# A change to a kernel

A Trainium2 kernel in Tile for eight cores. Each change is traced through the code before it is run; then its result is given, and at the end why.

## The inputs

From the reference program:

~~~python
D_MODEL = 1024
BATCH = 1
SEQ = 2048
DEPTH = 1
HEAD_DIM = 64
N_Q_HEADS = 8
N_KV_HEADS = 2
GROUP = N_Q_HEADS // N_KV_HEADS
ATTN_WIDTH = N_Q_HEADS * HEAD_DIM
KV_WIDTH = N_KV_HEADS * HEAD_DIM
WINDOW = 128
BLOCK = 128
ROT_DIM = HEAD_DIM // 4
ROPE_THETA = 500000.0
CONV_WIDTH = D_MODEL - ATTN_WIDTH
CONV_K = 3
MIX_WIDTH = ATTN_WIDTH + CONV_WIDTH
IN_SPLITS = [ATTN_WIDTH, KV_WIDTH, KV_WIDTH, ATTN_WIDTH,
             CONV_WIDTH, CONV_WIDTH, CONV_WIDTH, CONV_WIDTH]
IN_WIDTH = sum(IN_SPLITS)
EPS = 1e-5
kernel_name = "hybrid_swa_sink_shortconv_block"
_drawn_inputs = setup_float32
def setup_float32(seed: int = 0) -> dict:
    key = jax.random.key(0)
    ks = jax.random.split(key, 8)
    f32 = jnp.float32
    x = jax.random.normal(ks[0], (BATCH, SEQ, D_MODEL), f32)
    norm_g = 1.0 + 0.02 * jax.random.normal(ks[1], (D_MODEL,), f32)
    w_in = jax.random.normal(ks[2], (D_MODEL, IN_WIDTH), f32) * D_MODEL ** -0.5
    sinks = 0.5 * jax.random.normal(ks[3], (N_Q_HEADS,), f32)
    conv_w = jax.random.normal(ks[4], (CONV_K, CONV_WIDTH), f32) * CONV_K ** -0.5
    w_out = jax.random.normal(ks[5], (MIX_WIDTH, D_MODEL), f32) * MIX_WIDTH ** -0.5
    final_g = 1.0 + 0.02 * jax.random.normal(ks[6], (D_MODEL,), f32)
    return {"x": x, "norm_g": norm_g, "w_in": w_in, "sinks": sinks,
            "conv_w": conv_w, "w_out": w_out, "final_g": final_g}
def setup_float32(seed=0):
    import zlib
    import numpy as np
    out = dict(_drawn_inputs(seed))
    spreads = {}
    factors = {'norm_g': 3.397, 'sinks': 64.0, 'final_g': 7.503}
    for name, (base, spread) in spreads.items():
        noise = np.random.default_rng([zlib.crc32(name.encode()), seed]).standard_normal(out[name].shape)
        drawn = base * np.exp(spread * noise) if base else spread * noise
        out[name] = __import__('jax').numpy.asarray(drawn.astype(out[name].dtype))
    for name, factor in factors.items():
        out[name] = (out[name] * factor).astype(out[name].dtype)
    return out
def setup_inputs():
    return {k: jnp.asarray(v).astype(jnp.bfloat16) for k, v in setup_float32(0).items()}
~~~

## The kernel

This version passes the check below.

~~~python
import numpy as np
import ml_dtypes
from contextlib import ExitStack
from concourse import bass, mybir
from concourse.libnrt import PhysicalAddress, logical_to_physical_core_id
from concourse.replica_groups import get_dma_mask_from_physical
BF = mybir.dt.bfloat16
F32 = mybir.dt.float32
ALU = mybir.AluOpType
ACT = mybir.ActivationFunctionType
ET = mybir.EngineType
SEQ, D, NCORE = 2048, 1024, 8
TOK = SEQ // NCORE
KC = D // 128
QC, KCOL, VC, GA, BG, CG, HI, GC = 0, 512, 640, 768, 1280, 1792, 2304, 2816
EPS = 1e-5
NEG = -1e30
def input_shard_spec():
    return {"x": (None, ("core_a", "core_b", "hbm"), None)}
def _tables():
    freq = 500000.0 ** (-np.arange(0, 16, 2, dtype=np.float32) / 16.0)
    rope = np.zeros((NCORE, 128, 2, TOK), np.float32)
    mask = np.zeros((NCORE, 128, 2, 256), np.float32)
    flag = np.ones((NCORE, 128, 1), np.float32)
    flag[0] = 0.0
    qi = np.arange(128)[:, None]
    kj = np.arange(256)[None, :]
    band = (kj > qi) & (kj <= qi + 128)
    for c in range(NCORE):
        pos = (c * TOK + np.arange(TOK)).astype(np.float32)
        ang = pos[None, :] * freq[:, None].astype(np.float32)
        rope[c, :, 0, :] = 1.0
        for h in range(2):
            rope[c, h * 64 : h * 64 + 8, 0] = np.cos(ang)
            rope[c, h * 64 + 8 : h * 64 + 16, 0] = np.cos(ang)
            rope[c, h * 64 : h * 64 + 8, 1] = -np.sin(ang)
            rope[c, h * 64 + 8 : h * 64 + 16, 1] = np.sin(ang)
        for t in range(2):
            ok = band & ((kj >= 128) if (c == 0 and t == 0) else True)
            mask[c, :, t, :] = np.where(ok, 0.0, NEG)
    pairs = np.zeros((128, 2, 128), np.float32)
    for i, n in enumerate((64, 32)):
        pairs[:, i, :] = np.arange(128)[:, None] % n == np.arange(128)[None, :] % n
    sel = np.zeros((16, 4, 128), np.float32)
    for j in range(4):
        for p in range(128):
            h = 2 * j + p // 64
            sel[h, j, p] = sel[8 + h, j, p] = 0.5
    return rope, mask, flag, pairs, sel
def _phys(rank_base, rank):
    return logical_to_physical_core_id(rank_base + rank)
def _route(arm, dst_rank, engines=16):
    base = arm.logical - arm.logical % 8
    dst = _phys(base, dst_rank)
    mask = get_dma_mask_from_physical(int(arm) % 128, dst)
    bits = [b for b in range(16) if mask >> b & 1][:engines]
    pa = PhysicalAddress.from_phys(dst, node_id=arm.node_id_4)
    return dict(pid=pa.pnc, routing_id=pa.rid, dma_engine_mask=sum(1 << b for b in bits))
def _sent_by(arm, src_rank):
    base = arm.logical - arm.logical % 8
    full = bin(get_dma_mask_from_physical(_phys(base, src_rank), int(arm) % 128)).count("1")
    return min(full, 8) if src_rank in FAR else full
NEAR, FAR = (0, 1, 2, 3), (4, 5, 6, 7)
def kernel(tc, ins, outs):
    nc = tc.nc
    x, w_in, w_out = ins["x"], ins["w_in"], ins["w_out"]
    norm_g, sinks, conv_w, final_g = ins["norm_g"], ins["sinks"], ins["conv_w"], ins["final_g"]
    xr = x.rearrange("o s d -> (o s) d")
    outr = outs[0].rearrange("o s d -> (o s) d")
    bf = ml_dtypes.bfloat16
    rope_np, mask_np, flag_np, pair_np, sel_np = _tables()
    rope_d = nc.inline_tensor(rope_np.astype(bf), name="ropetab")
    mask_d = nc.inline_tensor(mask_np.astype(bf), name="masktab")
    flag_d = nc.inline_tensor(flag_np, name="flagtab")
    pair_d = nc.inline_tensor(pair_np, name="pairtab")
    sel_d = nc.inline_tensor(sel_np.astype(bf), name="seltab")
    with ExitStack() as st:
        cst = st.enter_context(tc.tile_pool(name="cst", bufs=1))
        wk = st.enter_context(tc.tile_pool(name="wk", bufs=2))
        ps = st.enter_context(tc.tile_pool(name="ps", bufs=8, space=bass.MemoryType.PSUM))
        def bank(dt=F32):
            return ps.tile([128, 512 if dt == F32 else 1024], dt, name="bank", tag="bank")
        recv1 = cst.tile([128, NCORE, D], BF, name="recv1")
        recv0 = cst.tile([128, NCORE, D], BF, name="recv0")
        HB = cst.tile([128, 3, 128], BF, name="HB")
        UH = cst.tile([128, 4, 2], BF, name="UH")
        cc = st.enter_context(
            tc.collective(
                replica_groups=[list(range(8))],
                shared_outs=[recv1[:], recv0[:], HB[:], UH[:]],
                sems=10,
            )
        )
        S_KV, S_U = cc.sems[0], cc.sems[1]
        S_NEAR, S_FAR = cc.sems[2:6], cc.sems[6:10]
        ident = cst.tile([128, 128], BF, name="ident")
        nc.gpsimd.memset(ident[:], 1.0)
        nc.gpsimd.affine_select(
            out=ident[:], in_=ident[:], compare_op=ALU.is_equal, fill=0.0, base=0, pattern=[[-1, 128]],
            channel_multiplier=1,
        )
        pid = nc.gpsimd.partition_id()
        xs = [cst.tile([128, D], BF, name=f"x{t}") for t in range(2)]
        small = cst.tile([8, 128], BF, name="small")
        smallw = cst.tile([12, 128], BF, name="smallw")
        nc.scalar.dma_start(out=small[:], in_=norm_g.rearrange("(k p) -> k p", p=128))
        nc.sync.dma_start(out=xs[1][:], in_=xr[128:256, :])
        nc.sync.dma_start(out=xs[0][:], in_=xr[0:128, :])
        win = cst.tile([128, KC, 3328], BF, name="win")
        wv = w_in.rearrange("(k p) c -> p k c", p=128)
        flight = []
        def paced(i, depth):
            if len(flight) >= depth:
                tc.add_manual_dep(
                    i.ins, flight[-depth].ins.name,
                    mybir.DependencyInfo(mybir.DependencyClass.Sync, mybir.DependencyReason.DATA),
                    reason="pace",
                )
            flight.append(i)
        def load_w(c0, n, depth=3):
            paced(nc.sync.dma_start(out=win[:, :, c0 : c0 + n], in_=wv[:, :, c0 : c0 + n]), depth)
        load_w(KCOL, 256)
        rope = cst.tile([128, 2, TOK], BF, name="rope")
        nc.gpsimd.dma_start(out=rope[:], in_=rope_d[bass.ds(pid, 1)].rearrange("c p a f -> (c p) a f"))
        mask = cst.tile([128, 2, 256], BF, name="mask")
        nc.gpsimd.dma_start(out=mask[:], in_=mask_d[bass.ds(pid, 1)].rearrange("c p a f -> (c p) a f"))
        flag = cst.tile([128, 1], F32, name="flag")
        nc.gpsimd.dma_start(out=flag[:], in_=flag_d[bass.ds(pid, 1), :, :].rearrange("c p f -> (c p) f"))
        load_w(QC, 256)
        load_w(QC + 256, 256)
        load_w(GA, 256)
        snk = cst.tile([128, 8], BF, name="snk")
        nc.sync.dma_start(out=snk[:], in_=sinks.rearrange("(o h) -> o h", o=1).partition_broadcast(128))
        nc.sync.dma_start(out=smallw[:], in_=conv_w.rearrange("j (t p) -> (j t) p", p=128))
        load_w(GA + 256, 256)
        for half in range(2):
            for base in (CG, HI):
                load_w(base + 256 * half, 256)
        sel = cst.tile([16, 4, 128], BF, name="sel")
        nc.sync.dma_start(out=sel[:], in_=sel_d[:, :, :])
        for half in range(2):
            for base in (GC, BG):
                load_w(base + 256 * half, 256)
        gfin = cst.tile([128, D], BF, name="gfin")
        gfin2 = cst.tile([128, 512], BF, name="gfin2")
        gfin4 = cst.tile([128, 256], BF, name="gfin4")
        pairm = cst.tile([128, 2, 128], F32, name="pairm")
        wout = cst.tile([128, KC, D], BF, name="wout")
        for hf in range(4):
            paced(nc.sync.dma_start(
                out=wout[:, 2 * hf : 2 * hf + 2, :],
                in_=w_out[256 * hf : 256 * hf + 256, :].rearrange("(t p) c -> p t c", p=128),
            ), 4)
        gf = final_g.rearrange("(o h) -> o h", o=1)
        nc.sync.dma_start(out=gfin[:], in_=gf.partition_broadcast(128))
        for n, g in ((2, gfin2), (4, gfin4)):
            w, p = D // n, 128 // n
            for c in range(n):
                nc.sync.dma_start(out=g[c * p : c * p + p, :], in_=gf[:, c * w : c * w + w].partition_broadcast(p))
        nc.sync.dma_start(out=pairm[:], in_=pair_d[:, :, :])
        mhalf = cst.tile([128, 1], F32, name="mhalf")
        nc.gpsimd.memset(mhalf[:], -0.5)
        epsc = cst.tile([128, 1], F32, name="epsc")
        nc.gpsimd.memset(epsc[:], EPS)
        warm = cst.tile([128, 512], BF, name="warm")
        nc.vector.memset(warm[:], 0.0)
        ones = cst.tile([128, 128], F32, name="ones")
        nc.vector.memset(ones[:], 1.0)
        tiny = cst.tile([128, 1], F32, name="tiny")
        mixT = cst.tile([128, KC, TOK], BF, name="mixT")
        xgT = cst.tile([128, KC, TOK], BF, name="xgT")
        xnT = cst.tile([128, KC, TOK], BF, name="xnT")
        KV = cst.tile([128, 2, 3, 128], BF, name="KV")
        qT = cst.tile([128, 4, TOK], BF, name="qT")
        sg = cst.tile([128, 4, TOK], BF, name="sg")
        U = cst.tile([128, 4, 2 + TOK], BF, name="U")
        Y = cst.tile([128, 4, TOK], BF, name="Y")
        us = cst.tile([128, 4, 2], BF, name="us")
        pcol = cst.tile([128, 20], F32, name="pcol")
        nsnk = cst.tile([128, 8], F32, name="nsnk")
        psnk = cst.tile([128, 8], F32, name="psnk")
        msq = cst.tile([128, 2], F32, name="msq")
        rin = cst.tile([128, 2], F32, name="rin")
        nrin = cst.tile([128, 2], F32, name="nrin")
        rb = cst.tile([128, TOK], F32, name="rb")
        st.enter_context(tc.manual_schedule(engines={ET.PE, ET.DVE, ET.Activation}))
        def dummy(n):
            for _ in range(n):
                wb = bank()
                nc.tensor.matmul(wb[:], lhsT=warm[:, 0:128], rhs=warm[:], start=True, stop=True)
        nc.scalar.activation(tiny[:], ones[:, 0:1], ACT.Exp)
        dummy(5)
        tp0 = bank(BF)
        nc.tensor.transpose(tp0[:, 0:8], small[:], ident[0:8, 0:8])
        nc.vector.tensor_copy(pcol[:, 0:8], tp0[:, 0:8])
        tps = {}
        for t in (1, 0):
            tps[t] = bank(BF)
            for k in range(KC):
                nc.tensor.transpose(tps[t][:, k * 128 : (k + 1) * 128], xs[t][:, k * 128 : (k + 1) * 128], ident[:])
        dummy(2)
        for t in (1, 0):
            junk = wk.tile([128, D], BF, name="junk", tag="junk", bufs=2)
            nc.scalar.activation(junk[:], xs[t][:], ACT.Square, scale=1.0 / 32, accum_out=msq[:, t : t + 1])
            nc.gpsimd.tensor_tensor(msq[:, t : t + 1], msq[:, t : t + 1], epsc[:], ALU.add)
            nc.gpsimd.tensor_tensor(rin[:, t : t + 1], msq[:, t : t + 1], mhalf[:], ALU.pow)
        for t in (1, 0):
            nd = 8 if t == 1 else 5
            nc.vector.tensor_tensor(
                xgT[:, 0:nd, t * 128 : (t + 1) * 128],
                tps[t][:, 0 : nd * 128].rearrange("p (k c) -> p k c", k=nd),
                pcol[:, 0:nd].unsqueeze(2).to_broadcast([128, nd, 128]),
                ALU.mult,
            )
            for k in range(nd, 8):
                nc.scalar.activation(
                    xgT[:, k, t * 128 : (t + 1) * 128], tps[t][:, k * 128 : (k + 1) * 128], ACT.Copy,
                    scale=pcol[:, k : k + 1],
                )
        def proj(o, c0, t0=0, t1=TOK, src=xnT):
            for k in range(KC):
                nc.tensor.matmul(
                    o, lhsT=win[:, k, c0 : c0 + 128], rhs=src[:, k, t0:t1], start=(k == 0), stop=(k == KC - 1)
                )
        shuf = [(i ^ 8) if i < 16 else i for i in range(32)]
        def rotate(raw, nj):
            n = nj * TOK
            sh = wk.tile([128, 512], BF, name="sh", tag="sh", bufs=2)
            nc.vector.stream_shuffle(sh[:, 0:n], raw[:, 0:n], shuf)
            v = lambda a: a[:, 0:n].rearrange("p (j t) -> p j t", j=nj)
            tb = lambda i: rope[:, i : i + 1, :].to_broadcast([128, nj, TOK])
            nc.vector.tensor_tensor(v(sh), v(sh), tb(1), ALU.mult)
            nc.vector.tensor_tensor(v(raw), v(raw), tb(0), ALU.mult)
            return sh
        def raw_tile():
            return wk.tile([128, 512], BF, name="raw", tag="raw", bufs=2)
        kp, vp, rp = bank(), bank(), bank()
        proj(kp[:, 0:TOK], KCOL, src=xgT)
        for t in (1, 0):
            dg = wk.tile([128, 128], F32, name="dg")
            nc.scalar.activation(dg[:], ident[:], ACT.Copy, scale=rin[:, t : t + 1])
            nc.tensor.matmul(rp[:, t * 128 : (t + 1) * 128], lhsT=ones[:], rhs=dg[:], start=True, stop=True)
        nc.scalar.copy(rb[:], rp[:, 0:TOK])
        for t in (1, 0):
            for k in range(KC):
                nc.tensor.matmul(
                    vp[:, t * 128 : (t + 1) * 128],
                    lhsT=xgT[:, k, t * 128 : (t + 1) * 128],
                    rhs=win[:, k, VC : VC + 128],
                    start=(k == 0),
                    stop=(k == KC - 1),
                )
            nc.scalar.activation(
                KV[:, t, 2, :], vp[:, t * 128 : (t + 1) * 128], ACT.Copy, scale=rin[:, t : t + 1]
            )
        nc.gpsimd.tensor_tensor(
            xnT[:, 6:8, :], xgT[:, 6:8, :], rb[:].unsqueeze(1).to_broadcast([128, 2, TOK]), ALU.mult
        )
        raw = raw_tile()
        nc.vector.tensor_tensor(raw[:, 0:TOK], kp[:, 0:TOK], rb[:], ALU.mult)
        sh = rotate(raw, 1)
        for z in range(2):
            p = slice(z * 64, z * 64 + 64)
            nc.vector.tensor_tensor(
                KV[p, :, z, :],
                raw[p, 0:TOK].rearrange("p (t c) -> p t c", t=2),
                sh[p, 0:TOK].rearrange("p (t c) -> p t c", t=2),
                ALU.add,
            )
        for z in range(2):
            p, o = slice(z * 64, z * 64 + 64), slice(64 - z * 64, 128 - z * 64)
            nc.vector.tensor_copy(KV[o, :, z, :], KV[p, :, z, :])
        for arm in tc.SwitchCoreId([ET.Pool]):
            cc.remote_dma(HB[:], KV[:, 1], remote_sem=S_KV, **_route(arm, (arm.logical + 1) % 8, 8))
        cc.wait_inc(S_KV, 8, acquire=[HB[:]])
        nc.vector.tensor_scalar(nrin[:], rin[:], -1.0, None, ALU.mult)
        for h in range(2):
            ks = slice(3 * h, 3 * h + 3)
            nc.vector.tensor_tensor(
                xnT[:, ks, :], xgT[:, ks, :], rb[:].unsqueeze(1).to_broadcast([128, 3, TOK]), ALU.mult
            )
        qraw = []
        for g in range(2):
            qp = bank()
            for i in range(2):
                proj(qp[:, i * TOK : (i + 1) * TOK], QC + (2 * g + i) * 128, src=xgT)
            raw = raw_tile()
            nc.scalar.activation(raw[:], qp[:], ACT.Copy, scale=0.125)
            sh = rotate(raw, 2)
            nc.vector.tensor_tensor(
                qT[:, 2 * g : 2 * g + 2, :].rearrange("p j t -> p (j t)"), raw[:], sh[:], ALU.add
            )
        tpw = bank(BF)
        nc.tensor.transpose(tpw[:, 0:12], smallw[:], ident[0:12, 0:12])
        nc.vector.tensor_scalar(pcol[:, 8:20], tpw[:, 0:12], 0.5, None, ALU.mult)
        nc.vector.tensor_scalar(nsnk[:], snk[:], -1.0, None, ALU.mult)
        nc.vector.tensor_copy(psnk[:], snk[:])
        def gate_attn(g):
            gp = bank()
            for i in range(2):
                proj(gp[:, i * TOK : (i + 1) * TOK], GA + (2 * g + i) * 128)
            th = wk.tile([128, 512], BF, name="th", tag="th", bufs=2)
            nc.scalar.activation(th[:], gp[:], ACT.Tanh, scale=0.5)
            nc.vector.scalar_tensor_tensor(
                sg[:, 2 * g : 2 * g + 2, :].rearrange("p j t -> p (j t)"), th[:], 1.0, gp[:], ALU.add, ALU.mult
            )
        class Att:
            pass
        att = []
        for t in range(2):
            a = Att()
            a.sb = {}
            a.PT = {}
            a.rmax = cst.tile([128, 8], F32, name=f"rmax{t}")
            a.nm = cst.tile([128, 8], F32, name=f"nm{t}")
            a.es = cst.tile([128, 8], F32, name=f"es{t}")
            a.den = cst.tile([128, 8], F32, name=f"den{t}")
            a.rden = cst.tile([128, 8], F32, name=f"rden{t}")
            a.rr = cst.tile([128, 16], BF, name=f"rr{t}")
            a.rT = cst.tile([16, 128], BF, name=f"rT{t}")
            a.sm = cst.tile([128, 8, 256], F32, name=f"sm{t}")
            a.P = cst.tile([128, 8, 256], BF, name=f"P{t}")
            a.PT = cst.tile([128, 2, 2, 4, 128], BF, name=f"PT{t}")
            a.sgb = cst.tile([128, 4, 128], BF, name=f"sgb{t}")
            att.append(a)
        def scores_mm(t, g):
            sb = att[t].sb[g] = [bank() for z in range(2)]
            for i in range(2):
                for z in range(2):
                    p = slice(z * 64, z * 64 + 64)
                    q = qT[p, 2 * g + i, t * 128 : (t + 1) * 128]
                    o = sb[z][:, i * 256 : i * 256 + 256]
                    if t == 1:
                        nc.tensor.matmul(
                            o.rearrange("p (b s) -> p b s", b=2), lhsT=q, rhs=KV[p, :, g, :], start=True, stop=True
                        )
                    else:
                        nc.tensor.matmul(o[:, 0:128], lhsT=q, rhs=HB[p, g, :], start=True, stop=True)
                        nc.tensor.matmul(o[:, 128:256], lhsT=q, rhs=KV[p, 0, g, :], start=True, stop=True)
        def scores_max(t, g):
            a = att[t]
            for z in range(2):
                for i in range(2):
                    h = 4 * g + 2 * i + z
                    nc.vector.tensor_tensor_reduce(
                        out=a.sm[:, h, :],
                        in0=a.sb[g][z][:, i * 256 : i * 256 + 256],
                        in1=mask[:, t, :],
                        scale=1.0,
                        scalar=NEG,
                        op0=ALU.add,
                        op1=ALU.max,
                        accum_out=a.rmax[:, h : h + 1],
                    )
            hs = slice(4 * g, 4 * g + 4)
            nc.vector.scalar_tensor_tensor(
                a.nm[:, hs], a.rmax[:, hs], nrin[:, t : t + 1], nsnk[:, hs], ALU.mult, ALU.min
            )
            nc.vector.tensor_tensor(a.es[:, hs], a.nm[:, hs], psnk[:, hs], ALU.add)
        def scores_exp(t, g):
            a = att[t]
            for j in range(4):
                h = 4 * g + j
                nc.scalar.activation(
                    a.P[:, h, :], a.sm[:, h, :], ACT.Exp, bias=a.nm[:, h : h + 1], scale=rin[:, t : t + 1],
                    accum_out=a.den[:, h : h + 1],
                )
            if g == 1:
                nc.scalar.activation(a.es[:], a.es[:], ACT.Exp)
        def denom(t):
            a = att[t]
            nc.vector.tensor_tensor(a.den[:], a.den[:], a.es[:], ALU.add)
            nc.vector.reciprocal(a.rden[:], a.den[:])
            nc.vector.tensor_copy(a.rr[:, 0:8], a.rden[:])
            nc.vector.tensor_tensor(a.rr[:, 8:16], a.rden[:], a.rr[:, 0:8], ALU.subtract)
        def denom_T(t):
            a = att[t]
            tp = bank(BF)
            nc.tensor.transpose(tp[0:16, 0:128], a.rr[:], ident[:])
            nc.scalar.copy(a.rT[:], tp[0:16, 0:128])
        def denom_gate(t):
            a = att[t]
            bc = bank()
            for j in range(4):
                nc.tensor.matmul(
                    bc[:, j * 128 : (j + 1) * 128], lhsT=sel[:, j, :], rhs=a.rT[:], start=True, stop=True
                )
            nc.vector.tensor_tensor(
                a.sgb[:], sg[:, :, t * 128 : (t + 1) * 128], bc[:].rearrange("p (j q) -> p j q", j=4), ALU.mult
            )
        def probs_T(t, g):
            a = att[t]
            tp = bank(BF)
            for b in range(2):
                for j in range(4):
                    o = (b * 4 + j) * 128
                    nc.tensor.transpose(tp[:, o : o + 128], a.P[:, g * 4 + j, b * 128 : (b + 1) * 128], ident[:])
            nc.scalar.copy(a.PT[:, g], tp[:].rearrange("p (b j q) -> p b j q", b=2, j=4))
        def attend(t):
            a = att[t]
            op = bank()
            for g in range(2):
                for b in range(2):
                    for z in range(2):
                        v = HB[:, 2, g * 64 : g * 64 + 64] if t + b == 0 else KV[:, t + b - 1, 2, g * 64 : g * 64 + 64]
                        nc.tensor.matmul(
                            op[z * 64 : z * 64 + 64, g * 256 : g * 256 + 256],
                            lhsT=v,
                            rhs=a.PT[:, g, b].rearrange("p (i z) q -> p z i q", z=2)[:, z],
                            start=(b == 0),
                            stop=(b == 1),
                        )
            nc.vector.tensor_tensor(
                mixT[:, 0:4, t * 128 : (t + 1) * 128], op[:].rearrange("p (j q) -> p j q", j=4), a.sgb[:], ALU.mult
            )
        def conv_in(e):
            cp = bank()
            proj(cp[:, 0:TOK], CG + e * 128)
            proj(cp[:, TOK : 2 * TOK], HI + e * 128)
            return cp
        def conv_u(e, cp):
            cs = wk.tile([128, TOK], BF, name="cs")
            nc.scalar.copy(cs[:], cp[:, 0:TOK])
            nc.vector.tensor_tensor(U[:, e, 2:], cp[:, TOK : 2 * TOK], cs[:], ALU.mult)
        def conv_taps(e):
            n = TOK - 2
            c = 8 + e
            nc.gpsimd.tensor_scalar(Y[:, e, 2:], U[:, e, 2 : 2 + n], pcol[:, c : c + 1], None, ALU.mult)
        def conv_taps2(e):
            n = TOK - 2
            for tap in (1, 2):
                c = 8 + 4 * tap + e
                nc.vector.scalar_tensor_tensor(
                    Y[:, e, 2:], U[:, e, 2 + tap : 2 + tap + n], pcol[:, c : c + 1], Y[:, e, 2:], ALU.mult, ALU.add
                )
        def conv_edge():
            nc.vector.tensor_scalar(U[:, :, 0:2], UH[:], flag[:], None, ALU.mult)
            acc = wk.tile([128, 4, 2], F32, name="acc")
            tmp = wk.tile([128, 4, 2], F32, name="tmp")
            w = lambda j: pcol[:, 8 + 4 * j : 12 + 4 * j].unsqueeze(2).to_broadcast([128, 4, 2])
            nc.vector.tensor_tensor(acc[:], U[:, :, 0:2], w(0), ALU.mult)
            nc.vector.tensor_tensor(tmp[:], U[:, :, 1:3], w(1), ALU.mult)
            nc.vector.tensor_tensor(acc[:], acc[:], tmp[:], ALU.add)
            nc.vector.tensor_tensor(tmp[:], U[:, :, 2:4], w(2), ALU.mult)
            nc.vector.tensor_tensor(Y[:, :, 0:2], acc[:], tmp[:], ALU.add)
        def conv_gate(e, t0, t1):
            gb = bank()
            n = t1 - t0
            for i in range(2):
                proj(gb[:, 2 * i * n : (2 * i + 1) * n], GC + (e + i) * 128, t0, t1)
                proj(gb[:, (2 * i + 1) * n : (2 * i + 2) * n], BG + (e + i) * 128, t0, t1)
            v = gb[:, 0 : 4 * n].rearrange("p (i a c) -> p i a c", i=2, a=2)
            th = wk.tile([128, 2, 128], BF, name="thc")
            nc.scalar.activation(th[:, :, 0:n], v[:, :, 0, :], ACT.Tanh, scale=0.5)
            sc = wk.tile([128, 2, 128], BF, name="sc")
            nc.vector.scalar_tensor_tensor(sc[:, :, 0:n], th[:, :, 0:n], 1.0, v[:, :, 0, :], ALU.add, ALU.mult)
            nc.vector.tensor_tensor(sc[:, :, 0:n], sc[:, :, 0:n], Y[:, e : e + 2, t0:t1], ALU.mult)
            nc.vector.tensor_tensor(mixT[:, 4 + e : 6 + e, t0:t1], v[:, :, 1, :], sc[:, :, 0:n], ALU.mult)
        PIECES = [(128, 128, 1), (0, 64, 2), (64, 32, 4), (96, 32, 4)]
        def landing(i, ranks):
            t0, n, _ = PIECES[i]
            recv = recv1 if t0 >= 128 else recv0
            return recv[t0 % 128 : t0 % 128 + n, ranks, :]
        def rows(i):
            t0, n, _ = PIECES[i]
            return outr.rearrange("(r p) d -> p r d", p=TOK)[t0 : t0 + n]
        def exchange(i, y, stores):
            t0, n, w = PIECES[i]
            for arm in tc.SwitchCoreId([ET.Pool, ET.SP]):
                rank = arm.logical % 8
                if rank or w > 1:
                    sem = S_NEAR[i] if rank in NEAR else S_FAR[i]
                    r = _route(arm, 0, 16 if rank in NEAR else 8)
                    pieces = []
                    for c in range(w):
                        cols = slice(c * D // w, (c + 1) * D // w)
                        dst = bass.Dst(
                            landing(i, rank)[:, cols], rid=r["routing_id"], pnc=r["pid"], write_sem=sem.sem
                        )
                        pieces.append(([y[c * n : c * n + n, :]], [dst]))
                    cc.remote_dma_fused(
                        [bass.RemoteDMATransfer(dma_engine_mask=r["dma_engine_mask"], pieces=pieces)]
                    )
                if rank == 0:
                    for j, far in stores:
                        ranks, sem = (FAR, S_FAR[j]) if far else (NEAR, S_NEAR[j])
                        sl = slice(ranks[0], ranks[-1] + 1)
                        cc.wait_entry_barrier(synchronizes=[landing(j, sl)])
                        cc.wait_inc(
                            sem, sum(_sent_by(arm, r) for r in ranks if r or j), acquire=[landing(j, sl)]
                        )
                        nc.sync.dma_start(out=rows(j)[:, sl, :], in_=landing(j, sl))
        def out_early():
            t = 1
            s2 = wk.tile([128, 2], F32, name="s2")
            jk = wk.tile([128, D], BF, name="junk2", tag="junk", bufs=2)
            ob = [bank(), bank()]
            for n in range(2):
                sl = slice(n * 512, (n + 1) * 512)
                nc.tensor.matmul(ob[n][:], lhsT=ident[:], rhs=xs[t][:, sl], start=True, stop=False)
                for k in range(KC):
                    nc.tensor.matmul(
                        ob[n][:], lhsT=mixT[:, k, t * 128 : (t + 1) * 128], rhs=wout[:, k, sl],
                        start=False, stop=(k == KC - 1),
                    )
                nc.scalar.activation(jk[:, sl], ob[n][:], ACT.Square, scale=1.0 / 32, accum_out=s2[:, n : n + 1])
            return ob, s2
        def out_early2(ob, s2):
            ms = wk.tile([128, 1], F32, name="ms")
            nc.vector.tensor_scalar(ms[:], s2[:, 0:1], s2[:, 1:2], EPS, ALU.add, ALU.add)
            r = wk.tile([128, 1], F32, name="rout")
            nc.gpsimd.tensor_tensor(r[:], ms[:], mhalf[:], ALU.pow)
            y = recv1[:, 0, :]
            for n in range(2):
                sl = slice(n * 512, (n + 1) * 512)
                nc.vector.scalar_tensor_tensor(y[:, sl], ob[n][:], r[:], gfin[:, sl], ALU.mult, ALU.mult)
            return y
        def out_late(i):
            t0, n, w = PIECES[i]
            f = D // w
            ob = bank()
            for k in range(-1, KC):
                for c in range(w):
                    cols = slice(c * f, c * f + f)
                    if k < 0:
                        l, rh = ident[:, t0 : t0 + n], xs[0][:, cols]
                    else:
                        l, rh = mixT[:, k, t0 : t0 + n], wout[:, k, cols]
                    nc.tensor.matmul(ob[c * n : c * n + n, 0:f], lhsT=l, rhs=rh, start=(k < 0), stop=(k == KC - 1))
            jk = wk.tile([128, 512], BF, name="junk3", tag="junk", bufs=2)
            s = wk.tile([128, 1], F32, name="s")
            nc.scalar.activation(jk[:, 0:f], ob[:, 0:f], ACT.Square, scale=1.0 / 32, accum_out=s[:])
            return ob, s
        def out_late2(i, ob, s):
            t0, n, w = PIECES[i]
            f = D // w
            pb = bank()
            nc.tensor.matmul(pb[:, 0:1], lhsT=pairm[:, w // 4, :], rhs=s[:], start=True, stop=True)
            ms = wk.tile([128, 1], F32, name="ms")
            nc.vector.tensor_scalar(ms[:], pb[:, 0:1], EPS, None, ALU.add)
            r = wk.tile([128, 1], F32, name="rout")
            nc.gpsimd.tensor_tensor(r[:], ms[:], mhalf[:], ALU.pow)
            y = cst.tile([128, f], BF, name=f"y0{i}")
            nc.vector.scalar_tensor_tensor(
                y[:], ob[:, 0:f], r[:], (gfin2 if w == 2 else gfin4)[:], ALU.mult, ALU.mult
            )
            return y
        gate_attn(0)
        gate_attn(1)
        scores_mm(1, 0)
        scores_mm(1, 1)
        scores_max(1, 0)
        scores_max(1, 1)
        c0 = conv_in(0)
        scores_exp(1, 0)
        scores_mm(0, 0)
        conv_u(0, c0)
        scores_max(0, 0)
        scores_exp(1, 1)
        c1 = conv_in(1)
        scores_mm(0, 1)
        denom(1)
        scores_max(0, 1)
        conv_u(1, c1)
        c2 = conv_in(2)
        probs_T(1, 0)
        probs_T(1, 1)
        denom_T(1)
        scores_exp(0, 0)
        conv_u(2, c2)
        conv_taps(0)
        conv_taps(1)
        c3 = conv_in(3)
        denom_gate(1)
        attend(1)
        conv_taps2(0)
        conv_taps2(1)
        conv_u(3, c3)
        nc.vector.tensor_copy(us[:], U[:, :, TOK : TOK + 2])
        for arm in tc.SwitchCoreId([ET.Pool]):
            cc.remote_dma(UH[:], us[:], remote_sem=S_U, **_route(arm, (arm.logical + 1) % 8, 8))
        cc.wait_inc(S_U, 8, acquire=[UH[:]])
        conv_taps(2)
        conv_taps(3)
        scores_exp(0, 1)
        conv_gate(0, 128, 256)
        denom(0)
        conv_taps2(2)
        conv_taps2(3)
        probs_T(0, 0)
        conv_gate(2, 128, 256)
        probs_T(0, 1)
        denom_T(0)
        o1 = out_early()
        denom_gate(0)
        conv_edge()
        attend(0)
        y1 = out_early2(*o1)
        exchange(0, y1, [])
        conv_gate(0, 0, 64)
        conv_gate(2, 0, 64)
        o2 = out_late(1)
        conv_gate(0, 64, 128)
        y2 = out_late2(1, *o2)
        exchange(1, y2, [(0, 0)])
        conv_gate(2, 64, 128)
        o3 = out_late(2)
        o4 = out_late(3)
        y3 = out_late2(2, *o3)
        exchange(2, y3, [(0, 1), (1, 0)])
        y4 = out_late2(3, *o4)
        exchange(3, y4, [(2, 0), (1, 1), (3, 0), (2, 1), (3, 1)])
~~~

## The check

Each version is built for the chip and then run in the instruction-level simulator with its race detector on. The run must end, and the outputs must be finite and agree with the reference within bounds. A version can fail by a data race, a semaphore race, a deadlock, NaN or inf, wrong values, a read of memory that it has not written, or a refusal by the build. The simulator fills memory that was never written with NaN and refuses most reads of bytes that still belong to an earlier tile. Tile gives a tile its slot at its first write; tiles of one tag take their slots in the order in which the code first writes them, while other ready work may be reordered; a deadlock over slots is found when the kernel is built.

## Change 1, to the kernel above

~~~diff
--- before.py
+++ after.py
@@ -80,19 +80,18 @@
         ps = st.enter_context(tc.tile_pool(name="ps", bufs=8, space=bass.MemoryType.PSUM))
         def bank(dt=F32):
             return ps.tile([128, 512 if dt == F32 else 1024], dt, name="bank", tag="bank")
-        recv1 = cst.tile([128, NCORE, D], BF, name="recv1")
-        recv0 = cst.tile([128, NCORE, D], BF, name="recv0")
+        recv = [cst.tile([128, NCORE, D], BF, name=f"recv{t}") for t in range(2)]
         HB = cst.tile([128, 3, 128], BF, name="HB")
         UH = cst.tile([128, 4, 2], BF, name="UH")
         cc = st.enter_context(
             tc.collective(
                 replica_groups=[list(range(8))],
-                shared_outs=[recv1[:], recv0[:], HB[:], UH[:]],
-                sems=10,
+                shared_outs=[recv[1][:], recv[0][:], HB[:], UH[:]],
+                sems=12,
             )
         )
         S_KV, S_U = cc.sems[0], cc.sems[1]
-        S_NEAR, S_FAR = cc.sems[2:6], cc.sems[6:10]
+        S_NEAR, S_FAR = cc.sems[2:7], cc.sems[7:12]
         ident = cst.tile([128, 128], BF, name="ident")
         nc.gpsimd.memset(ident[:], 1.0)
         nc.gpsimd.affine_select(
@@ -141,7 +140,6 @@
         for half in range(2):
             for base in (GC, BG):
                 load_w(base + 256 * half, 256)
-        gfin = cst.tile([128, D], BF, name="gfin")
         gfin2 = cst.tile([128, 512], BF, name="gfin2")
         gfin4 = cst.tile([128, 256], BF, name="gfin4")
         pairm = cst.tile([128, 2, 128], F32, name="pairm")
@@ -152,7 +150,6 @@
                 in_=w_out[256 * hf : 256 * hf + 256, :].rearrange("(t p) c -> p t c", p=128),
             ), 4)
         gf = final_g.rearrange("(o h) -> o h", o=1)
-        nc.sync.dma_start(out=gfin[:], in_=gf.partition_broadcast(128))
         for n, g in ((2, gfin2), (4, gfin4)):
             w, p = D // n, 128 // n
             for c in range(n):
@@ -223,12 +220,12 @@
                     o, lhsT=win[:, k, c0 : c0 + 128], rhs=src[:, k, t0:t1], start=(k == 0), stop=(k == KC - 1)
                 )
         shuf = [(i ^ 8) if i < 16 else i for i in range(32)]
-        def rotate(raw, nj):
-            n = nj * TOK
+        def rotate(raw, nj, t0, t1):
+            n = nj * (t1 - t0)
             sh = wk.tile([128, 512], BF, name="sh", tag="sh", bufs=2)
             nc.vector.stream_shuffle(sh[:, 0:n], raw[:, 0:n], shuf)
             v = lambda a: a[:, 0:n].rearrange("p (j t) -> p j t", j=nj)
-            tb = lambda i: rope[:, i : i + 1, :].to_broadcast([128, nj, TOK])
+            tb = lambda i: rope[:, i : i + 1, t0:t1].to_broadcast([128, nj, t1 - t0])
             nc.vector.tensor_tensor(v(sh), v(sh), tb(1), ALU.mult)
             nc.vector.tensor_tensor(v(raw), v(raw), tb(0), ALU.mult)
             return sh
@@ -258,7 +255,7 @@
         )
         raw = raw_tile()
         nc.vector.tensor_tensor(raw[:, 0:TOK], kp[:, 0:TOK], rb[:], ALU.mult)
-        sh = rotate(raw, 1)
+        sh = rotate(raw, 1, 0, TOK)
         for z in range(2):
             p = slice(z * 64, z * 64 + 64)
             nc.vector.tensor_tensor(
@@ -279,31 +276,34 @@
             nc.vector.tensor_tensor(
                 xnT[:, ks, :], xgT[:, ks, :], rb[:].unsqueeze(1).to_broadcast([128, 3, TOK]), ALU.mult
             )
-        qraw = []
-        for g in range(2):
+        def query(t):
             qp = bank()
-            for i in range(2):
-                proj(qp[:, i * TOK : (i + 1) * TOK], QC + (2 * g + i) * 128, src=xgT)
+            for j in range(4):
+                proj(qp[:, j * 128 : (j + 1) * 128], QC + j * 128, t * 128, t * 128 + 128, src=xgT)
             raw = raw_tile()
             nc.scalar.activation(raw[:], qp[:], ACT.Copy, scale=0.125)
-            sh = rotate(raw, 2)
-            nc.vector.tensor_tensor(
-                qT[:, 2 * g : 2 * g + 2, :].rearrange("p j t -> p (j t)"), raw[:], sh[:], ALU.add
-            )
+            return raw
+        def query_rope(t, raw):
+            sh = rotate(raw, 4, t * 128, t * 128 + 128)
+            v = lambda a: a[:].rearrange("p (j t) -> p j t", j=4)
+            nc.vector.tensor_tensor(qT[:, :, t * 128 : t * 128 + 128], v(raw), v(sh), ALU.add)
+        raw1 = query(1)
+        raw0 = query(0)
+        query_rope(1, raw1)
         tpw = bank(BF)
         nc.tensor.transpose(tpw[:, 0:12], smallw[:], ident[0:12, 0:12])
         nc.vector.tensor_scalar(pcol[:, 8:20], tpw[:, 0:12], 0.5, None, ALU.mult)
         nc.vector.tensor_scalar(nsnk[:], snk[:], -1.0, None, ALU.mult)
         nc.vector.tensor_copy(psnk[:], snk[:])
-        def gate_attn(g):
+        def gate_attn(t):
+            tk = slice(t * 128, t * 128 + 128)
             gp = bank()
-            for i in range(2):
-                proj(gp[:, i * TOK : (i + 1) * TOK], GA + (2 * g + i) * 128)
+            for j in range(4):
+                proj(gp[:, j * 128 : (j + 1) * 128], GA + j * 128, t * 128, t * 128 + 128)
             th = wk.tile([128, 512], BF, name="th", tag="th", bufs=2)
             nc.scalar.activation(th[:], gp[:], ACT.Tanh, scale=0.5)
-            nc.vector.scalar_tensor_tensor(
-                sg[:, 2 * g : 2 * g + 2, :].rearrange("p j t -> p (j t)"), th[:], 1.0, gp[:], ALU.add, ALU.mult
-            )
+            v = lambda a: a[:].rearrange("p (j t) -> p j t", j=4)
+            return lambda: nc.vector.scalar_tensor_tensor(sg[:, :, tk], v(th), 1.0, v(gp), ALU.add, ALU.mult)
         class Att:
             pass
         att = []
@@ -413,25 +413,29 @@
             nc.vector.tensor_tensor(
                 mixT[:, 0:4, t * 128 : (t + 1) * 128], op[:].rearrange("p (j q) -> p j q", j=4), a.sgb[:], ALU.mult
             )
-        def conv_in(e):
+        SPAN = [(0, 126), (126, 256)]
+        def conv_in(e, t):
+            t0, t1 = SPAN[t]
             cp = bank()
-            proj(cp[:, 0:TOK], CG + e * 128)
-            proj(cp[:, TOK : 2 * TOK], HI + e * 128)
-            return cp
-        def conv_u(e, cp):
-            cs = wk.tile([128, TOK], BF, name="cs")
-            nc.scalar.copy(cs[:], cp[:, 0:TOK])
-            nc.vector.tensor_tensor(U[:, e, 2:], cp[:, TOK : 2 * TOK], cs[:], ALU.mult)
-        def conv_taps(e):
-            n = TOK - 2
-            c = 8 + e
-            nc.gpsimd.tensor_scalar(Y[:, e, 2:], U[:, e, 2 : 2 + n], pcol[:, c : c + 1], None, ALU.mult)
-        def conv_taps2(e):
-            n = TOK - 2
+            proj(cp[:, 0 : t1 - t0], CG + e * 128, t0, t1)
+            proj(cp[:, 256 : 256 + t1 - t0], HI + e * 128, t0, t1)
+            cs = wk.tile([128, 130], BF, name="cs", tag="cs", bufs=4)
+            nc.scalar.copy(cs[:, 0 : t1 - t0], cp[:, 0 : t1 - t0])
+            return cp, cs
+        def conv_u(e, t, cp, cs):
+            t0, t1 = SPAN[t]
+            nc.vector.tensor_tensor(
+                U[:, e, 2 + t0 : 2 + t1], cp[:, 256 : 256 + t1 - t0], cs[:, 0 : t1 - t0], ALU.mult
+            )
+        def conv_tap0(e, t):
+            a, b = (128, 256) if t else (2, 128)
+            nc.gpsimd.tensor_scalar(Y[:, e, a:b], U[:, e, a:b], pcol[:, 8 + e : 9 + e], None, ALU.mult)
+        def conv_taps(e, t):
+            a, b = (128, 256) if t else (2, 128)
             for tap in (1, 2):
                 c = 8 + 4 * tap + e
                 nc.vector.scalar_tensor_tensor(
-                    Y[:, e, 2:], U[:, e, 2 + tap : 2 + tap + n], pcol[:, c : c + 1], Y[:, e, 2:], ALU.mult, ALU.add
+                    Y[:, e, a:b], U[:, e, a + tap : b + tap], pcol[:, c : c + 1], Y[:, e, a:b], ALU.mult, ALU.add
                 )
         def conv_edge():
             nc.vector.tensor_scalar(U[:, :, 0:2], UH[:], flag[:], None, ALU.mult)
@@ -443,24 +447,26 @@
             nc.vector.tensor_tensor(acc[:], acc[:], tmp[:], ALU.add)
             nc.vector.tensor_tensor(tmp[:], U[:, :, 2:4], w(2), ALU.mult)
             nc.vector.tensor_tensor(Y[:, :, 0:2], acc[:], tmp[:], ALU.add)
-        def conv_gate(e, t0, t1):
+        def conv_gate(es, t0, t1):
             gb = bank()
-            n = t1 - t0
-            for i in range(2):
-                proj(gb[:, 2 * i * n : (2 * i + 1) * n], GC + (e + i) * 128, t0, t1)
-                proj(gb[:, (2 * i + 1) * n : (2 * i + 2) * n], BG + (e + i) * 128, t0, t1)
-            v = gb[:, 0 : 4 * n].rearrange("p (i a c) -> p i a c", i=2, a=2)
-            th = wk.tile([128, 2, 128], BF, name="thc")
-            nc.scalar.activation(th[:, :, 0:n], v[:, :, 0, :], ACT.Tanh, scale=0.5)
-            sc = wk.tile([128, 2, 128], BF, name="sc")
-            nc.vector.scalar_tensor_tensor(sc[:, :, 0:n], th[:, :, 0:n], 1.0, v[:, :, 0, :], ALU.add, ALU.mult)
-            nc.vector.tensor_tensor(sc[:, :, 0:n], sc[:, :, 0:n], Y[:, e : e + 2, t0:t1], ALU.mult)
-            nc.vector.tensor_tensor(mixT[:, 4 + e : 6 + e, t0:t1], v[:, :, 1, :], sc[:, :, 0:n], ALU.mult)
-        PIECES = [(128, 128, 1), (0, 64, 2), (64, 32, 4), (96, 32, 4)]
+            n, m = t1 - t0, len(es)
+            for a, base in ((0, GC), (1, BG)):
+                for i, e in enumerate(es):
+                    o = (a * m + i) * n
+                    proj(gb[:, o : o + n], base + e * 128, t0, t1)
+            v = gb[:, 0 : 2 * m * n].rearrange("p (a i c) -> p a i c", a=2, i=m)
+            th = wk.tile([128, m, n], BF, name="thc", tag="thc", bufs=2)
+            nc.scalar.activation(th[:], v[:, 0], ACT.Tanh, scale=0.5)
+            def rest():
+                sc = wk.tile([128, m, n], BF, name="sc", tag="sc", bufs=2)
+                nc.vector.scalar_tensor_tensor(sc[:], th[:], 1.0, v[:, 0], ALU.add, ALU.mult)
+                nc.vector.tensor_tensor(sc[:], sc[:], Y[:, es[0] : es[-1] + 1, t0:t1], ALU.mult)
+                nc.vector.tensor_tensor(mixT[:, 4 + es[0] : 5 + es[-1], t0:t1], v[:, 1], sc[:], ALU.mult)
+            return rest
+        PIECES = [(128, 64, 2), (192, 64, 2), (0, 64, 2), (64, 32, 4), (96, 32, 4)]
         def landing(i, ranks):
             t0, n, _ = PIECES[i]
-            recv = recv1 if t0 >= 128 else recv0
-            return recv[t0 % 128 : t0 % 128 + n, ranks, :]
+            return recv[t0 // 128][t0 % 128 : t0 % 128 + n, ranks, :]
         def rows(i):
             t0, n, _ = PIECES[i]
             return outr.rearrange("(r p) d -> p r d", p=TOK)[t0 : t0 + n]
@@ -468,7 +474,7 @@
             t0, n, w = PIECES[i]
             for arm in tc.SwitchCoreId([ET.Pool, ET.SP]):
                 rank = arm.logical % 8
-                if rank or w > 1:
+                if rank:
                     sem = S_NEAR[i] if rank in NEAR else S_FAR[i]
                     r = _route(arm, 0, 16 if rank in NEAR else 8)
                     pieces = []
@@ -481,41 +487,14 @@
                     cc.remote_dma_fused(
                         [bass.RemoteDMATransfer(dma_engine_mask=r["dma_engine_mask"], pieces=pieces)]
                     )
-                if rank == 0:
+                else:
                     for j, far in stores:
                         ranks, sem = (FAR, S_FAR[j]) if far else (NEAR, S_NEAR[j])
                         sl = slice(ranks[0], ranks[-1] + 1)
                         cc.wait_entry_barrier(synchronizes=[landing(j, sl)])
-                        cc.wait_inc(
-                            sem, sum(_sent_by(arm, r) for r in ranks if r or j), acquire=[landing(j, sl)]
-                        )
+                        cc.wait_inc(sem, sum(_sent_by(arm, r) for r in ranks if r), acquire=[landing(j, sl)])
                         nc.sync.dma_start(out=rows(j)[:, sl, :], in_=landing(j, sl))
-        def out_early():
-            t = 1
-            s2 = wk.tile([128, 2], F32, name="s2")
-            jk = wk.tile([128, D], BF, name="junk2", tag="junk", bufs=2)
-            ob = [bank(), bank()]
-            for n in range(2):
-                sl = slice(n * 512, (n + 1) * 512)
-                nc.tensor.matmul(ob[n][:], lhsT=ident[:], rhs=xs[t][:, sl], start=True, stop=False)
-                for k in range(KC):
-                    nc.tensor.matmul(
-                        ob[n][:], lhsT=mixT[:, k, t * 128 : (t + 1) * 128], rhs=wout[:, k, sl],
-                        start=False, stop=(k == KC - 1),
-                    )
-                nc.scalar.activation(jk[:, sl], ob[n][:], ACT.Square, scale=1.0 / 32, accum_out=s2[:, n : n + 1])
-            return ob, s2
-        def out_early2(ob, s2):
-            ms = wk.tile([128, 1], F32, name="ms")
-            nc.vector.tensor_scalar(ms[:], s2[:, 0:1], s2[:, 1:2], EPS, ALU.add, ALU.add)
-            r = wk.tile([128, 1], F32, name="rout")
-            nc.gpsimd.tensor_tensor(r[:], ms[:], mhalf[:], ALU.pow)
-            y = recv1[:, 0, :]
-            for n in range(2):
-                sl = slice(n * 512, (n + 1) * 512)
-                nc.vector.scalar_tensor_tensor(y[:, sl], ob[n][:], r[:], gfin[:, sl], ALU.mult, ALU.mult)
-            return y
-        def out_late(i):
+        def output(i):
             t0, n, w = PIECES[i]
             f = D // w
             ob = bank()
@@ -523,7 +502,7 @@
                 for c in range(w):
                     cols = slice(c * f, c * f + f)
                     if k < 0:
-                        l, rh = ident[:, t0 : t0 + n], xs[0][:, cols]
+                        l, rh = ident[:, t0 % 128 : t0 % 128 + n], xs[t0 // 128][:, cols]
                     else:
                         l, rh = mixT[:, k, t0 : t0 + n], wout[:, k, cols]
                     nc.tensor.matmul(ob[c * n : c * n + n, 0:f], lhsT=l, rhs=rh, start=(k < 0), stop=(k == KC - 1))
@@ -531,7 +510,7 @@
             s = wk.tile([128, 1], F32, name="s")
             nc.scalar.activation(jk[:, 0:f], ob[:, 0:f], ACT.Square, scale=1.0 / 32, accum_out=s[:])
             return ob, s
-        def out_late2(i, ob, s):
+        def output2(i, ob, s):
             t0, n, w = PIECES[i]
             f = D // w
             pb = bank()
@@ -540,73 +519,97 @@
             nc.vector.tensor_scalar(ms[:], pb[:, 0:1], EPS, None, ALU.add)
             r = wk.tile([128, 1], F32, name="rout")
             nc.gpsimd.tensor_tensor(r[:], ms[:], mhalf[:], ALU.pow)
-            y = cst.tile([128, f], BF, name=f"y0{i}")
+            y = cst.tile([128, f], BF, name=f"y{i}")
             nc.vector.scalar_tensor_tensor(
                 y[:], ob[:, 0:f], r[:], (gfin2 if w == 2 else gfin4)[:], ALU.mult, ALU.mult
             )
             return y
-        gate_attn(0)
-        gate_attn(1)
+        def own_rows(i, y, copy):
+            t0, n, w = PIECES[i]
+            f = D // w
+            for c in range(w):
+                copy(landing(i, 0)[:, c * f : c * f + f], y[c * n : c * n + n, :])
+        sg1 = gate_attn(1)
         scores_mm(1, 0)
         scores_mm(1, 1)
+        sg1()
         scores_max(1, 0)
+        sg0 = gate_attn(0)
+        scores_exp(1, 0)
+        cu = [conv_in(0, 1), conv_in(1, 1)]
         scores_max(1, 1)
-        c0 = conv_in(0)
-        scores_exp(1, 0)
+        sg0()
+        query_rope(0, raw0)
+        conv_u(0, 1, *cu[0])
+        conv_u(1, 1, *cu[1])
+        scores_exp(1, 1)
+        cu = [conv_in(2, 1), conv_in(3, 1)]
+        conv_u(2, 1, *cu[0])
+        conv_u(3, 1, *cu[1])
+        nc.vector.tensor_copy(us[:], U[:, :, TOK : TOK + 2])
+        for e in range(4):
+            conv_tap0(e, 1)
         scores_mm(0, 0)
-        conv_u(0, c0)
+        scores_mm(0, 1)
+        for arm in tc.SwitchCoreId([ET.Pool]):
+            cc.remote_dma(UH[:], us[:], remote_sem=S_U, **_route(arm, (arm.logical + 1) % 8, 8))
+        cc.wait_inc(S_U, 8, acquire=[UH[:]])
+        denom(1)
         scores_max(0, 0)
-        scores_exp(1, 1)
-        c1 = conv_in(1)
-        scores_mm(0, 1)
-        denom(1)
-        scores_max(0, 1)
-        conv_u(1, c1)
-        c2 = conv_in(2)
         probs_T(1, 0)
         probs_T(1, 1)
         denom_T(1)
+        for e in range(2):
+            conv_taps(e, 1)
+        g1 = conv_gate((0, 1), 128, 256)
         scores_exp(0, 0)
-        conv_u(2, c2)
-        conv_taps(0)
-        conv_taps(1)
-        c3 = conv_in(3)
+        g1()
+        scores_max(0, 1)
         denom_gate(1)
         attend(1)
-        conv_taps2(0)
-        conv_taps2(1)
-        conv_u(3, c3)
-        nc.vector.tensor_copy(us[:], U[:, :, TOK : TOK + 2])
-        for arm in tc.SwitchCoreId([ET.Pool]):
-            cc.remote_dma(UH[:], us[:], remote_sem=S_U, **_route(arm, (arm.logical + 1) % 8, 8))
-        cc.wait_inc(S_U, 8, acquire=[UH[:]])
-        conv_taps(2)
-        conv_taps(3)
+        cu = [conv_in(0, 0), conv_in(1, 0)]
+        conv_u(0, 0, *cu[0])
+        conv_u(1, 0, *cu[1])
+        for e in range(2, 4):
+            conv_taps(e, 1)
+        g1 = conv_gate((2, 3), 128, 256)
+        g1()
         scores_exp(0, 1)
-        conv_gate(0, 128, 256)
+        cu = [conv_in(2, 0), conv_in(3, 0)]
+        conv_u(2, 0, *cu[0])
+        conv_u(3, 0, *cu[1])
+        for e in range(4):
+            conv_tap0(e, 0)
         denom(0)
-        conv_taps2(2)
-        conv_taps2(3)
+        o0 = output(0)
+        for e in range(4):
+            conv_taps(e, 0)
+        conv_edge()
         probs_T(0, 0)
-        conv_gate(2, 128, 256)
+        y0 = output2(0, *o0)
+        exchange(0, y0, [(0, 0), (0, 1)])
+        o1 = output(1)
+        own_rows(0, y0, nc.scalar.copy)
         probs_T(0, 1)
         denom_T(0)
-        o1 = out_early()
+        y1 = output2(1, *o1)
+        exchange(1, y1, [(1, 0), (1, 1)])
         denom_gate(0)
-        conv_edge()
         attend(0)
-        y1 = out_early2(*o1)
-        exchange(0, y1, [])
-        conv_gate(0, 0, 64)
-        conv_gate(2, 0, 64)
-        o2 = out_late(1)
-        conv_gate(0, 64, 128)
-        y2 = out_late2(1, *o2)
-        exchange(1, y2, [(0, 0)])
-        conv_gate(2, 64, 128)
-        o3 = out_late(2)
-        o4 = out_late(3)
-        y3 = out_late2(2, *o3)
-        exchange(2, y3, [(0, 1), (1, 0)])
-        y4 = out_late2(3, *o4)
-        exchange(3, y4, [(2, 0), (1, 1), (3, 0), (2, 1), (3, 1)])
+        ga = conv_gate((0, 1, 2, 3), 0, 64)
+        own_rows(1, y1, nc.scalar.copy)
+        ga()
+        o2 = output(2)
+        gb = conv_gate((0, 1, 2, 3), 64, 128)
+        y2 = output2(2, *o2)
+        exchange(2, y2, [(2, 0)])
+        gb()
+        o3 = output(3)
+        o4 = output(4)
+        own_rows(2, y2, nc.scalar.copy)
+        y3 = output2(3, *o3)
+        exchange(3, y3, [(2, 1), (3, 0)])
+        y4 = output2(4, *o4)
+        own_rows(3, y3, nc.scalar.copy)
+        own_rows(4, y4, nc.vector.tensor_copy)
+        exchange(4, y4, [(3, 1), (4, 0), (4, 1)])
~~~

### Trace

1. The diff, hunk by hunk.
 - `recv1`/`recv0` become the list `recv`. `sems` goes from 10 to 12, giving S_NEAR and S_FAR five entries each.
 - `gfin` and its load are removed.
 - `rotate` takes t0, t1. Queries are made per token half, and `gate_attn` per half with a deferred DVE op.
 - The conv is split by `SPAN` = (0,126), (126,256). `cs` has 4 slots. Taps are split at 128.
 - `conv_gate` takes a list of e and returns `rest`.
 - `PIECES` has five entries. Rank 0 no longer sends to itself, and its wait counts drop rank 0.
 - `out_early`/`out_early2` are removed. `output`/`output2` serve every piece, and `own_rows` is new.
 - The main sequence is reordered.

2. Semaphores. `cc.sems[2:7]` and `cc.sems[7:12]` are 5 + 5, plus S_KV and S_U, so 12. Pieces 0 to 4 index 0 to 4. Rank 0 sends nothing under `if rank:`, and the wait sums `for r in ranks if r`, so NEAR counts ranks 1, 2, 3 and FAR counts 4 to 7. The senders' engine limits (16 for NEAR, 8 for FAR) are the ones `_sent_by` uses. Increments and waits agree.

3. Queries. `proj` writes four 128-column blocks, 512 fp32, one bank. `raw` has 2 slots: the K tile, raw1, then raw0 in the K slot. The last K readers are the DVE adds into `KV`, which precede. `query_rope(0, raw0)` comes before `scores_mm(0, 0)`, so qT for tokens 0..127 is written before its read; `query_rope(1, raw1)` precedes `scores_mm(1, 0)`. The rope slice `t0:t1` and n = 4*128 = 512 match.

4. Gates. `th` has 2 slots and two uses. `sg1()` and `sg0()` run before `denom_gate(1)` and `denom_gate(0)`, the first readers of `sg`.

5. Conv indices. Token u sits in U column 2+u. Span 1 gives U 128..257, span 0 gives U 2..127. For t=1, Y 128..255 reads tap 0 from U 128..255, tap 1 from 129..256, tap 2 from 130..257, all in span 1. For t=0, Y 2..127 reads U 2..127, 3..128 and 4..129. Columns 128 and 129 come from span 1, written earlier. The edge reads U 0..3; columns 2, 3 come from `conv_u(e, 0)`, issued before. `cp[:, 256:386]` stays inside 512. The `us` copy of U 256..257 follows all four span-1 products.

6. Are PSUM slots able to deadlock? Live banks in program order: at `conv_in(0, 1)`, `conv_in(1, 1)` there are two sb(1,1) banks, one gate bank and two cp, 5 in all. At the two `scores_mm(0, *)` there are 4. After `scores_max(0, 0)` two remain beside the transposes. In the tail there are an ob or two, a gate bank and a pb. Each stays under 8, and each release depends only on earlier code, so PE running ahead merely stalls. `thc` and `sc` have 2 slots, each `rest` being called before a third `conv_gate` starts. `cs` holds at most four. This closes by the counts.

7. `conv_gate`: 2*m*n is 512 for (m=2, n=128) and for (m=4, n=64). `v[:, 0]` is GC and `v[:, 1]` is BG, as the loop over `(0, GC), (1, BG)` writes. The Y rows it takes are tapped before `rest` is called: `conv_taps(2..3, 1)` precede the second g1(), and `conv_taps(e, 0)` and `conv_edge` precede ga().

8. Output pieces. For (128,64,2), `ob[c*64 : c*64+64, 0:512]` starts at partitions 0 and 64. For n=32 it starts at 0, 32, 64, 96. `t0 % 128` picks ident columns, and `xs[t0 // 128]` the right half. `pairm[:, w // 4]` gives index 0 for w=2 (period 64) and 1 for w=4 (period 32). The mean square sums w blocks of the row, as required. mixT for 128..255 is complete by `attend(1)` and both g1() calls, before `output(0)`. The ACT copies in `own_rows` move to starts that are multiples of 32; they are SBUF to SBUF.

9. Who writes rank 0's slot of `recv` on rank 0? In the earlier kernel `y = recv1[:, 0, :]` was written straight there for piece 0, and for the later pieces `if rank or w > 1:` made rank 0 send to itself, counted by `if r or j`. Both are gone. The only writer left is `own_rows`, via `copy(landing(i, 0)[:, ...], y[...])`. The reader is `nc.sync.dma_start(out=rows(j)[:, sl, :], in_=landing(j, sl))`, and for NEAR `sl` is slice(0, 4), which includes slot 0.

10. The order of those two, per piece:
 - piece 0: `exchange(0, y0, [(0, 0), (0, 1)])`, then `o1 = output(1)`, then `own_rows(0, y0, nc.scalar.copy)`. The store (0,0) is written first.
 - piece 1: `exchange(1, y1, [(1, 0), (1, 1)])`, with `own_rows(1, ...)` after `ga = conv_gate(...)`. Store first.
 - piece 2: `exchange(2, y2, [(2, 0)])`, with `own_rows(2, ...)` after `output(4)`. Store first.
 - piece 3: (3,0) is in `exchange(3, ...)`, with `own_rows(3, ...)` afterwards. Store first.
 - piece 4: `own_rows(4, y4, nc.vector.tensor_copy)` precedes `exchange(4, ...)`. In order.

11. Could something hold the store back until the copy? Tile derives dependencies from the traced order, so a copy written after the store becomes a write-after-read that waits for the store, the wrong direction. The wait `cc.wait_inc(sem, ..., acquire=[landing(j, sl)])` counts increments of ranks 1 to 3 only; it lists slot 0's region but puts no bytes there. `wait_entry_barrier` writes no data either. Nothing else in the printed code writes `recv[1][0:64, 0, :]`; no memset touches recv. So on rank 0 the store of (0,0) reads 64 partitions of 1024 bf16 never written. This holds on every schedule Tile keeps.

12. How it shows: the bytes are NaN fill, carried by DMA into output rows 128..191, then rows 192..255, 0..63 and 64..95. The copy and store are ordered through Tile's tracking, so a race is not the first reading. Whether the stop comes at the read or at the finiteness test of the output, the fault is an unwritten read.

13. Weighing. Steps 2 to 8 close on counts and order. The fault of steps 9 to 11 is certain and first met at the store (0,0) in `exchange(0, ...)`; pieces 1, 2 and 3 repeat it. The forecast is failure by a read of memory never written, with NaN in the output as its consequence.

Verdict before the run: it reads memory that it has not written, or goes out of bounds (chance of passing: 4 in 100).

### Result

The version read memory that it had not written, or went out of bounds.

~~~text
concourse.bass_interp.WorkerFailure: Worker process crashed during simulation: 1 (exit code 1)
Worker 1 raised RuntimeError: Attempt to read data for sbuf tensor recv1_104 (id: 7) accessed memory that's partially uninitialized
~~~

## Trying a fix

Steps 9 to 11 found this fault. `recv1_104` matches `recv[1]`, where piece 0 lands; slot 0 is unwritten when store (0, 0) reads it. The 1 in "Worker 1" is a worker's number. Each NEAR store of pieces 0 to 3 must follow its `own_rows`; FAR stores omit slot 0.

~~~diff
--- before.py
+++ after.py
@@ -588,5 +588,5 @@
         probs_T(0, 0)
         y0 = output2(0, *o0)
-        exchange(0, y0, [(0, 0), (0, 1)])
+        exchange(0, y0, [(0, 1)])
         o1 = output(1)
         own_rows(0, y0, nc.scalar.copy)
@@ -594,5 +594,5 @@
         denom_T(0)
         y1 = output2(1, *o1)
-        exchange(1, y1, [(1, 0), (1, 1)])
+        exchange(1, y1, [(0, 0), (1, 1)])
         denom_gate(0)
         attend(0)
@@ -603,5 +603,5 @@
         gb = conv_gate((0, 1, 2, 3), 64, 128)
         y2 = output2(2, *o2)
-        exchange(2, y2, [(2, 0)])
+        exchange(2, y2, [(1, 0)])
         gb()
         o3 = output(3)
@@ -609,7 +609,7 @@
         own_rows(2, y2, nc.scalar.copy)
         y3 = output2(3, *o3)
-        exchange(3, y3, [(2, 1), (3, 0)])
+        exchange(3, y3, [(2, 0), (2, 1)])
         y4 = output2(4, *o4)
         own_rows(3, y3, nc.scalar.copy)
         own_rows(4, y4, nc.vector.tensor_copy)
-        exchange(4, y4, [(3, 1), (4, 0), (4, 1)])
+        exchange(4, y4, [(3, 0), (3, 1), (4, 0), (4, 1)])
~~~

Each NEAR store moves to an exchange written after its piece's `own_rows`, so Tile makes it wait for that copy. All ten stores still occur once, with unchanged counts and no new tile or semaphore. The copies keep their places in the manual Activation order. What remains is a fault in the reordered convolution, gates or PSUM use that the early stop hid; the counts in the trace speak against one. Chance of passing: 86 in 100.

The patched version passed the check.

The run confirms that the read of unwritten bytes is gone and that no second fault stopped the check; the patched version was not run on a chip. The patch cures the fault and gives up the chance to issue four near stores one exchange earlier. Calling `own_rows` before each exchange is the other place to mend. "Each NEAR store moves" is too wide: (4, 0) stays in `exchange(4, ...)`, already after its copy. That copy, `own_rows(4, y4, nc.vector.tensor_copy)`, keeps its place in the Vector order; only the copies of pieces 0 to 3 are in the Activation order.

## Why change 1 failed

The check refused the store's read of bytes never written, and the order of a local write and a local read follows the code: a copy traced after the store can only wait for it. Before the change `y = recv1[:, 0, :]` filled rank 0's slot ahead of piece 0's store. For the later pieces rank 0 sent to itself, and `if r or j` counted that send. By the failing order a chip would store whatever slot 0 then held into rank 0's rows (not run).

The trace in hindsight. Steps 9 and 10 decided it, and step 11 closed the escape through the wait's count; all three hold. Step 12 left open where the stop would come. The result puts it at the read itself, so the NaN that steps 12 and 13 expected in the output was never reached in the failing run. The message gives a tensor and not a piece: piece 0 is likely, as its store is traced first, and pieces 2 and 3 lie in `recv[0]`, which the message does not name. The pass of the patched version, which moves only near stores, bears out that the far stores needed no move.

To carry over. When a change replaces a core's send to itself, or a direct write, by a local copy, check for each piece that the copy is traced before the store that reads that core's slot, since the semaphore wait covers only the peers' bytes.
